# A change to a kernel

A Trainium2 kernel in raw Bass. Each change is traced through the code before it is run; then its result is given, and at the end why.

## The inputs

From the reference program:

~~~python
D_MODEL = 1024
BATCH = 1
SEQ = 512
DEPTH = 2
MIX_WIDTH = D_MODEL
GDN_HEADS = 4
GDN_DK = D_MODEL // 8
GDN_DV = D_MODEL // 8
GDN_CONV = 4
GDN_CHUNK = 64
GDN_QK = GDN_HEADS * GDN_DK
GDN_V = GDN_HEADS * GDN_DV
SC_WIDTH = D_MODEL // 4
SC_CONV = 3
DIFF_HEADS = 4
DIFF_DV = D_MODEL // 16
DIFF_DQK = DIFF_DV // 2
DIFF_QK = DIFF_HEADS * 2 * DIFF_DQK
DIFF_V = DIFF_HEADS * DIFF_DV
ATTN_BLOCK = 128
REL_BUCKETS = 32
REL_MAX_DIST = 128
PEER_HEADS = 8
PEER_KEYS = 128
PEER_EXPERTS = PEER_KEYS * PEER_KEYS
PEER_TOPK = 16
PEER_DKEY = D_MODEL // 4
PEER_BLOCK = 128
EPS = 1e-6
IN_SPLITS = (GDN_QK, GDN_QK, GDN_V, GDN_V, GDN_HEADS, GDN_HEADS,
             SC_WIDTH, SC_WIDTH, SC_WIDTH,
             DIFF_QK, DIFF_QK, DIFF_V)
IN_WIDTH = 2 * GDN_QK + 2 * GDN_V + 2 * GDN_HEADS + 3 * SC_WIDTH + 2 * DIFF_QK + DIFF_V
kernel_name = 'hybrid_gdn_shortconv_diffattn_peer'
_drawn_inputs = setup_inputs
def setup_inputs(seed: int = 0) -> dict:
    key = jax.random.key(seed)
    ks = jax.random.split(key, 20)
    f32 = jnp.float32
    def nrm(k, shape, scale):
        return jax.random.normal(k, shape, f32) * scale
    dt = jnp.exp(jax.random.uniform(ks[6], (DEPTH, GDN_HEADS), f32, math.log(1e-3), math.log(1e-1)))
    return {
        'x': nrm(ks[0], (BATCH, SEQ, D_MODEL), 1.0),
        'rel_bias': nrm(ks[1], (REL_BUCKETS, DIFF_HEADS), 0.5),
        'attn_norm': 1.0 + nrm(ks[2], (DEPTH, D_MODEL), 0.02),
        'w_in': nrm(ks[3], (DEPTH, D_MODEL, IN_WIDTH), D_MODEL ** -0.5),
        'gdn_conv': nrm(ks[4], (DEPTH, GDN_CONV, 2 * GDN_QK + GDN_V), GDN_CONV ** -0.5),
        'gdn_a_log': jnp.log(jax.random.uniform(ks[5], (DEPTH, GDN_HEADS), f32, 1.0, 16.0)),
        'gdn_dt_bias': dt + jnp.log(-jnp.expm1(-dt)),
        'gdn_out_norm': 1.0 + nrm(ks[7], (DEPTH, GDN_DV), 0.02),
        'sc_conv': nrm(ks[8], (DEPTH, SC_CONV, SC_WIDTH), SC_CONV ** -0.5),
        'diff_q_norm': 1.0 + nrm(ks[9], (DEPTH, DIFF_DQK), 0.02),
        'diff_k_norm': 1.0 + nrm(ks[10], (DEPTH, DIFF_DQK), 0.02),
        'diff_lambda': nrm(ks[11], (DEPTH, 4, DIFF_DQK), 0.1),
        'diff_subln': 1.0 + nrm(ks[12], (DEPTH, DIFF_DV), 0.02),
        'w_out': nrm(ks[13], (DEPTH, MIX_WIDTH, D_MODEL), MIX_WIDTH ** -0.5),
        'ffn_norm': 1.0 + nrm(ks[14], (DEPTH, D_MODEL), 0.02),
        'peer_wq': nrm(ks[15], (DEPTH, D_MODEL, PEER_HEADS * PEER_DKEY), D_MODEL ** -0.5),
        'peer_keys': nrm(ks[16], (DEPTH, PEER_HEADS, 2, PEER_KEYS, PEER_DKEY // 2), (PEER_DKEY // 2) ** -0.5),
        'peer_u': nrm(ks[17], (DEPTH, PEER_EXPERTS, D_MODEL), D_MODEL ** -0.5),
        'peer_v': nrm(ks[18], (DEPTH, PEER_EXPERTS, D_MODEL), 0.25),
    }
def setup_inputs(seed=0):
    import zlib
    import numpy as np
    out = dict(_drawn_inputs(seed))
    spreads = {}
    factors = {'gdn_out_norm': 3.085, 'diff_q_norm': 3.234, 'diff_k_norm': 3.213, 'diff_subln': 3.407}
    for name, (base, spread) in spreads.items():
        noise = np.random.default_rng([zlib.crc32(name.encode()), seed]).standard_normal(out[name].shape)
        drawn = base * np.exp(spread * noise) if base else spread * noise
        out[name] = jnp.asarray(drawn.astype(out[name].dtype))
    for name, factor in factors.items():
        out[name] = (out[name] * factor).astype(out[name].dtype)
    return out
~~~

## The kernel

This version passes the check below. Parts that the changes do not touch are left out, as marked.

~~~python
import math
from contextlib import ExitStack
import concourse.bass as bass
import numpy as np
from concourse import mybir
P = 128
D = 1024
SEQ = 512
DEPTH = 2
TILES = SEQ // P
PAIRS = DEPTH * TILES
KC = D // P
# ... lines 13 to 16 left out
IN_W = 3592
C_Z, C_B, C_A, C_SC, C_DQ, C_DV = 1536, 2048, 2052, 2056, 2824, 3336
BLK = IN_W // 8
BUCKETS = 32
# ... lines 21 to 32 left out
LEVELS = 7
WSLOTS = 4
# ... lines 35 to 41 stand in the diff
          + [n for h in range(1, 4) for n in (f"lg{h}0", f"lg{h}1", f"aT{h-1}", f"pv{h-1}")] + ["aT3", "pv3", "zT"]
          + ["op0", "op1", "mT0", "mT1"] + [f"wq{i}" for i in range(4)] + [f"qT{i}" for i in range(4)] + [f"sc{i}" for i in range(4)])
PLAN = ([("n0", 2, 0, 3), ("pj0", 2, 0, 1), ("pj1", 0, 2, 0), ("pj2", 0, 2, 0), ("pj3", 0, 2, 0), ("xT", 0, 1, 0), ("pj4", 0, 1, 0), ("pj5", 0, 1, 0), ("pj6", 0, 1, 0),
# ... lines 45 to 49 left out
def sequence(plan):
    out, n = [], {"V": 0, "U": 0}
    for name, v, u, _ in plan:
        for i in range(max(u, v)):
            for kind, k in (("V", v), ("U", u)):
                if i < k:
                    out.append((name, kind, n[kind]))
# ... lines 57 to 59 left out
SEQ_A, SEQ_TAIL = sequence(PLAN), sequence(TAIL)
PE_TAKES = [rows for _, v, _, rows in PLAN for _ in range(v)]
# ... lines 62 to 73 stand in the diff
    AX = mybir.AxisListType.X
    ctx = ExitStack()
    with ctx:
        def sb(name, cols, dt=f32):
            return ctx.enter_context(nc.sbuf_tensor(name, [P, cols], dt))
        def sem(name):
            return ctx.enter_context(nc.semaphore(name))
        hbuf = sb("hbuf", TILES * D)
        ring = sb("ring", SLOTS * UNIT * D)
        preA, preB = ring[:, 0:8 * D], ring[:, 8 * D:16 * D]
        wring = sb("wring", WSLOTS * 2048)
        nT = sb("nT", D)
        n2A = sb("n2A", D)
        n2U = sb("n2U", D)
        proj = sb("proj", IN_W)
        par = sb("par", P_W)
        state = sb("state", GH * P)
        strip = sb("strip", 4 * STRIP)
        keyT = sb("keyT", 2 * SEQ)
        vcache = sb("vcache", TILES * 256)
        ident = sb("ident", P)
        triu = sb("triu", P)
        ones = sb("ones", P)
        lmask = sb("lmask", LEVELS * P)
        iota16 = sb("iota16", TOPK)
        carry = sb("carry", PAIRS)
        hist = sb("hist", 12 * 3)
        shist = sb("shist", 2 * 2)
        diag = sb("diag", 2 * (UNIT - 1) * P)
# ... lines 103 to 108 stand in the diff
        step_names = ["dve_chain", "act_chain", "var_ready", "sd_ready", "par_loaded", "keys_loaded", "h_copied", "ssq_ready",
                      "normed", "conv_in", "conv_done", "silu_done", "gate_arg", "gate_exp", "gate_ln", "g_ready", "gc_ready",
# ... lines 111 to 117 stand in the diff
        step_sems = list(S.values()) + full + free
        row_in = [sem(f"row{r}") for r in range(SLOTS * UNIT)]
        usedU, usedV, usedVd, idx_ready, idxT_ready = sem("usedU"), sem("usedV_pe"), sem("usedV_dve"), sem("idx_ready"), sem("idxT_ready")
        wrow = [sem(f"weights{i}") for i in range(WSLOTS)]
        w_used = sem("w_used")
# ... lines 123 to 127 left out
        pro_chain, met = sem("pro_chain"), sem("steps_met")
        def v3(ap, b, c):
            return ap.rearrange("p (b c) -> p b c", b=b, c=c)
# ... lines 131 to 133 left out
        def layer(j):
            return j // TILES
        def cut(ap, size, i):
            return ap[:, bass.ds(i * size, size)]
        conv_x, conv_y, sT, xs, tapv = ar[:, 0:1572], ar[:, 1572:3108], ar[:, 3108:3876], ar[:, 3876:4136], ar[:, 4136:5672]
        sq, kb, qhT, khT, kbT, qgT = ar[:, 0:1024], ar[:, 1024:1536], ar[:, 1536:2048], ar[:, 2048:2560], ar[:, 2560:3072], ar[:, 3072:3584]
        et, lt, xm, mxa = ar[:, 3584:4096], ar[:, 4096:4608], ar[:, 4608:5120], ar[:, 5120:5632]
        mxb, tm = ar[:, 0:512], ar[:, 512:1024]
# ... lines 142 to 147 stand in the diff
        scores = proj[:, 0:2048]
        topv, topi, topf = proj[:, 2048:2304], proj[:, 2304:2560].bitcast(u32), proj[:, 2560:2816]
        best, pos, posx = proj[:, 2816:2944], proj[:, 2944:3072].bitcast(u32), proj[:, 3072:3200].bitcast(u32)
        posf, e0, e1 = proj[:, 3200:3328], proj[:, 3328:3456], proj[:, 3456:3584]
        ssq, var, sd, rstd = small[:, 0:16], small[:, 16:32], small[:, 32:48], small[:, 48:64]
# ... lines 153 to 161 left out
        vT = peer_v.rearrange("l e d -> (l e) d")
        def wslot(i, n):
# ... lines 164 to 174 stand in the diff
                for pos, (where, kind, n) in enumerate(seq):
                    if where == name and gathered and not (first and kind == "V" and n < SLOTS):
# ... lines 177 to 188 left out
        def _(sp):
            sp.dma_start(hbuf[:].rearrange("p (t d) -> p t d", t=TILES), x[0].rearrange("(t p) d -> p t d", p=P)).then_inc(pro_load, 16)
            sp.dma_start(preB[0:ROWS_OH, 0:GW], bucket_onehot).then_inc(pro_bias, 16)
            sp.dma_start(preB[0:BUCKETS, 1024:1028], rel_bias).then_inc(pro_bias, 16)
            for l in range(DEPTH):
                o = l * P_W
                for dst, src in ((PG, attn_norm[l]), (PG + D, ffn_norm[l]), (P_ON, gdn_out_norm[l]), (P_QG, diff_q_norm[l]),
                                 (P_QG + 32, diff_k_norm[l]), (P_SUB, diff_subln[l]), (P_NA, gdn_a_log[l]), (P_DT, gdn_dt_bias[l]),
                                 (2 * P_W + l * P - o, diff_lambda[l].rearrange("a b -> (a b)"))):
                    n = src.shape[0]
                    sp.dma_start(preA[:, o + dst:o + dst + n], src.partition_broadcast(P)).then_inc(pro_misc, 16)
# ... lines 200 to 209 stand in the diff
                        src, n, half, b = w_out_d, 512, i % 2, (i - 16) // 2
                    else:
                        src, n, half, b = wq_d, 512, i % 2, (i - 20) // 2
# ... lines 213 to 221 stand in the diff
            sp.wait_ge(out_done, 16)
        @block.gpsimd
        def _(pool):
            n = [0]
            def link(ins):
                n[0] += 1
                ins.then_inc(pro_pool, 1)
                pool.wait_ge(pro_pool, n[0])
            link(nc.gpsimd.memset(ident[:], 0.0))
            link(nc.gpsimd.affine_select(out=ident[:], in_=ident[:], compare_op=ALU.not_equal, fill=1.0, base=0, pattern=[[-1, P]], channel_multiplier=1))
# ... lines 232 to 244 left out
            def gather(t, first, seq, pos):
# ... lines 246 to 264 left out
                for r in range(UNIT):
# ... lines 266 to 270 left out
                    else:
                        table, idx = vT, idxU[:, UNIT * unit_of(n) + r:UNIT * unit_of(n) + r + 1]
# ... lines 273 to 278 stand in the diff
            schedule(pool, step)
            for pos in range(SLOTS):
                gather(PAIRS + 1, False, SEQ_TAIL, pos)
        @block.scalar
# ... lines 283 to 299 stand in the diff
            def root(n):
                roots[0] += 1
                act.wait_ge(S["var_ready"], roots[0])
                nc.scalar.activation(sd[:, 0:n], var[:, 0:n], ACT.Sqrt).then_inc(S["sd_ready"], 1)
            def diags(t, first, q):
                if q >= 2 and not (first and q < SLOTS + 2):
                    act.wait_ge(usedV, pe_count(t, q - 1))
                if q == SLOTS:
                    act.wait_ge(S["coef_ready"], 1)
                for r in range(PE_TAKES[q % NU]):
                    d, kk = (UNIT - 1) * (q % 2) + r, UNIT * unit_of(q) + r
                    nc.scalar.activation(diag[:, d * P:(d + 1) * P], ident[:], ACT.Copy, scale=coefV[:, kk:kk + 1]).then_inc(S["diag_ready"], 1)
            def stage_a(j, mix, u):
# ... lines 313 to 326 stand in the diff
                    empty(f"xT{i}", v3(conv_x, 12, 131)[:, 4 * i:4 * i + 4, 3:131], 512, src=lambda w: v3(w[:], 4, P))
                mix("xT")
                proj_out(4)
                act.wait_ge(S["gate_arg"], 1)
                nc.scalar.activation(beta, proj[:, C_B:C_B + 4], ACT.Sigmoid).then_inc(S["gb_sig"], 1)
                nc.scalar.activation(ga1, ga1, ACT.Exp).then_inc(S["gate_exp"], 1)
                proj_out(5)
# ... lines 334 to 339 stand in the diff
                proj_out(7)
                got("sT0", sT[:, 0:512])
                empty("sT1", sT[:, 512:768], 256)
                mix("conv")
                empty("gcum", small[:, 84:92], 8)
# ... lines 345 to 355 left out
                got("qhT", qhT)
                got("khT", khT)
                got("kbT", kbT)
                got("qgT", qgT)
                mix("X0")
                for m in range(1, LEVELS):
                    mix(f"L{m}")
                    if m == 3:
                        root(16)
                    if m == LEVELS - 1:
                        w = filled("dT")
# ... lines 367 to 373 stand in the diff
                got("vn", vnew)
                got("oo", osb)
                mix("sn")
                root(4)
                for h in range(4):
                    o = h * STRIP + 384
                    jj = j % TILES
                    nc.scalar.activation(win[:, 512 * h:512 * h + 512], strip[:, bass.ds(o - 128 * jj, 512)], ACT.Copy).then_inc(S["window_ready"], 1)
                got("yT", nT[:, 0:512])
# ... lines 383 to 385 left out
                for h in range(4):
                    for m in range(2):
                        act.wait_ge(S["lg_ready"], 2 * h + m + 1)
                        o = ((h % 2) * 2 + m) * 512
                        nc.scalar.activation(lgs[:, o:o + 512], lgs[:, o:o + 512], ACT.Exp, bias=lneg[:, 2 * h + m:2 * h + m + 1],
                                             accum_out=lsum[:, 2 * h + m:2 * h + m + 1]).then_inc(S["exp_ready"], 1)
                    if h:
                        mix(f"at{h}")
                        got(f"aT{h-1}", aTs[:, 512 * ((h - 1) % 2):512 * ((h - 1) % 2) + 512])
                        empty(f"pv{h-1}", od[:, 64 * (h - 1):64 * h], 64)
                got("aT3", aTs[:, 512:1024])
                empty("pv3", od[:, 192:256], 64)
                mix("pv3")
                root(4)
                empty("zT", nT[:, 768:1024], 256)
                mix("op0")
# ... lines 402 to 408 stand in the diff
                    got(f"mT{i}", nT[:, 512 * i:512 * i + 512])
                for i in range(4):
                    mix(f"wq{i}")
                    got(f"wq{i}", proj[:, 512 * i:512 * i + 512])
                for i in range(4):
                    got(f"qT{i}", qTp[:, 512 * i:512 * i + 512])
# ... lines 415 to 421 stand in the diff
                act.wait_ge(S["gates_arg"], 1)
                nc.scalar.activation(best, best, ACT.Exp).then_inc(S["gates_exp"], 1)
                mix("r8")
                mix("r9")
            def gelu():
                act.wait_ge(S["dots_done"], 1)
                nc.scalar.activation(hid[:], hid[:], ACT.Gelu).then_inc(S["gelu_ready"], 1)
# ... lines 429 to 434 stand in the diff
            for h in range(4):
                for q in range(2):
                    i = 2 * h + q
                    act.wait_ge(pro_pe, i + 1)
                    nc.scalar.activation(preB[:, 4096 + 512 * i:4096 + 512 * i + 512], work[i % 4][:], ACT.Copy).then_inc(pro_act, 1)
            act.wait_ge(pro_act, 8)
            for h in range(4):
                act.dma_start(strip_scr[h], preB[:, 4096 + h * GW:4096 + (h + 1) * GW]).then_inc(pro_scr, 16)
            for i in range(8):
                act.wait_ge(pro_pe, 9 + i)
                nc.scalar.activation(ar[:, 1024 + 512 * i:1536 + 512 * i], work[i % 4][:], ACT.Copy).then_inc(pro_keyT, 1)
# ... lines 446 to 453 left out
            for l in range(DEPTH):
                act.dma_start(par_scr[l], preA[:, l * P_W:(l + 1) * P_W]).then_inc(pro_scr, 16)
                act.dma_start(keys_scr[l], ar[:, 1024 + 2048 * l:1024 + 2048 * (l + 1)]).then_inc(pro_scr, 16)
            act.wait_ge(pro_scr, 128)
            for h in range(4):
                src = strip_scr[h].rearrange("p n -> (p n)")[127:127 + P * (GW - 1)].rearrange("(p n) -> p n", n=GW - 1)[:, 0:STRIP]
                act.dma_start(strip[:, h * STRIP:(h + 1) * STRIP], src).then_inc(pro_scr, 16)
            act.dma_start(par[:], par_scr[0]).then_inc(pro_scr, 16)
            act.wait_ge(pro_scr, 208)
            act.drain().then_inc(act_end, 1)
# ... lines 464 to 469 stand in the diff
                else:
                    mix("last_n")
                    gelu()
                    mix("last_v")
                finish(t + 1, a)
            schedule(act, step)
            for q in range(SLOTS):
                diags(PAIRS + 1, False, q)
# ... lines 478 to 491 stand in the diff
                for i, s in enumerate(blocks):
                    ins = nc.tensor.transpose(w[:, i * P:(i + 1) * P], s, ident[:])
                filled(name, ins)
            def blocks(ap, n):
                return [ap[:, i * P:(i + 1) * P] for i in range(n)]
            def heads(name, pairs):
                w = fill(name)
                for i, (l, r) in enumerate(pairs):
                    ins = nc.tensor.matmul(w[:, i * P:(i + 1) * P], l, r, start=True, stop=True)
                filled(name, ins)
            def rows_v(t, first, q, pos):
                m = unit_of(q)
                if m == 0 and not first:
                    pe.wait_ge(S["acc_read"], 1)
                for r in range(PE_TAKES[q]):
                    d, s = (UNIT - 1) * (q % 2) + r, UNIT * (pos % SLOTS) + r
                    pe.wait_ge(S["diag_ready"], PE_DONE[q] + r + 1 - (PE_DONE[SLOTS] if first else 0))
                    pe.wait_ge(row_in[s], row_count(t, pos))
                    for c in range(2):
# ... lines 511 to 543 stand in the diff
                pe.wait_ge(S["g_ready"], 1)
                w = fill("gcum")
                nc.tensor.matmul(w[:, 0:4], triu[:], g, start=True, stop=True)
                filled("gcum", nc.tensor.matmul(w[:, 4:8], ones[:], g, start=True, stop=True))
                pe.wait_ge(S["g_ready"], 2)
                heads("grow", [(gbc[:, h * P:(h + 1) * P], triu[:]) for h in range(GH)])
                pe.wait_ge(S["silu_done"], 1)
                for i in range(3):
                    flip(f"cN{i}", blocks(conv_y[:, 512 * i:512 * i + 512], 4))
# ... lines 553 to 591 left out
                for h in range(GH):
                    s = slice(h * P, (h + 1) * P)
                    nc.tensor.matmul(w[:, s], ttm[:, s], vb[:, s], start=True, stop=False)
                    ins = nc.tensor.matmul(w[:, s], nwT[:, s], state[:, s], start=False, stop=True)
# ... lines 596 to 599 left out
                for h in range(GH):
                    s = slice(h * P, (h + 1) * P)
                    nc.tensor.matmul(w[:, s], qgT[:, s], state[:, s], start=True, stop=False)
                    ins = nc.tensor.matmul(w[:, s], et[:, s], vnew[:, s], start=False, stop=True)
# ... lines 604 to 614 left out
                def values(h):
# ... lines 616 to 620 left out
                    for kt in range(TILES):
                        ins = nc.tensor.matmul(w[:, 0:64], aTs[:, 512 * (h % 2) + kt * P:512 * (h % 2) + (kt + 1) * P],
# ... lines 623 to 626 left out
                flip("yT", blocks(osb, 4))
# ... lines 628 to 635 left out
                flip("zT", blocks(od, 2))
                out_of("yT")
# ... lines 638 to 652 stand in the diff
                    flip(f"qT{i}", blocks(proj[:, 512 * i:512 * i + 512], 4))
                out_of("qT3")
                pe.wait_ge(S["keys_loaded"], 16)
                for i in range(4):
                    out_of(f"qT{i}")
# ... lines 658 to 672 left out
            for i in range(8):
# ... lines 674 to 676 left out
                for a in range(4):
                    b = 4 * i + a
                    ins = nc.tensor.transpose(work[i % 4][:, a * P:(a + 1) * P], wring[:, b * P:(b + 1) * P], ident[:])
                ins.then_inc(pro_pe, 1)
            for b in range(12):
                nc.tensor.transpose(work[4][:, b * 8:(b + 1) * 8], preB[0:8, 2048 + b * P:2048 + (b + 1) * P], ident[0:8, 0:8])
            for b in range(2):
                ins = nc.tensor.transpose(work[4][:, 128 + b * 8:134 + b * 8], preA[0:6, 5120 + b * P:5120 + (b + 1) * P], ident[0:6, 0:6])
            ins.then_inc(pro_pe, 1)
            pe.drain().then_inc(pe_end, 1)
# ... lines 687 to 692 stand in the diff
                else:
                    mix("last_n")
                    mix("last_v")
                pe.drain().then_inc(pe_end, 1)
                pe.wait_ge(step_go, t + 2)
                pe.sem_inc(met, 1)
            schedule(pe, step)
            for q in range(SLOTS):
                rows_v(PAIRS + 1, False, q, q)
        @block.vector
        def _(dve):
            count = {}
            V = nc.vector
            def link(ins, signal="dve_chain"):
                if isinstance(signal, str):
                    count[signal] = count.get(signal, 0) + 1
                    signal = (S[signal], count[signal])
# ... lines 710 to 723 stand in the diff
                V.tensor_scalar(var[:, 0:n], ssq[:, 0:n], 1.0 / width, EPS, ALU.mult, ALU.add).then_inc(S["var_ready"], 1)
                roots[0] += 1
                dve.wait_ge(S["sd_ready"], roots[0])
                link(V.reciprocal(rstd[:, 0:n], sd[:, 0:n]))
            def squares(tmp, ap, n, w):
                link(V.tensor_tensor(tmp, ap, ap, ALU.mult))
                link(V.tensor_reduce(ssq[:, 0:n], v3(tmp, n, w), AX, ALU.add))
            def dots(t, m, pos):
                for r in range(UNIT):
# ... lines 733 to 735 left out
                    V.tensor_tensor_reduce(out=rw, in0=rw, in1=n2U[:], scale=1.0, scalar=0.0, op0=ALU.mult, op1=ALU.add,
                                           accum_out=hid[:, kk:kk + 1]).then_inc(usedU, 1)
# ... lines 738 to 747 left out
            def top16(n, w, src, vals, inds, mix, r):
                for part in range(2):
                    o = 8 * part
                    for i in range(n):
                        ins = V.max(out=vals[:, 16 * i + o:16 * i + o + 8], in_=src[:, w * i:w * i + w])
                    link(ins)
                    mix(f"r{r + 3 * part}")
                    for i in range(n):
                        ins = V.max_index(out=inds[:, 16 * i + o:16 * i + o + 8], in_max=vals[:, 16 * i + o:16 * i + o + 8], in_values=src[:, w * i:w * i + w])
                    link(ins)
                    if part == 0:
                        mix(f"r{r + 1}")
                    if part == 0:
                        for i in range(n):
                            ins = V.match_replace(out=src[:, w * i:w * i + w], in_to_replace=vals[:, 16 * i:16 * i + 8],
                                                  in_values=src[:, w * i:w * i + w], imm_value=-3e38)
                        link(ins)
# ... lines 765 to 780 stand in the diff
                        sums_in(j)
                for i in range(3):
                    emptied(f"xT{i}")
                cw = v3(par[:, P_CW:P_CW + 48], 12, TAPS)
                def tap(t):
                    link(V.tensor_tensor(t3, x3[:, :, t:t + P], rep(cw[:, :, t], 2, P), ALU.mult))
                    link(V.tensor_tensor(y3, y3, t3, ALU.add), "conv_done" if t == TAPS - 1 else "dve_chain")
                link(V.tensor_tensor(y3, x3[:, :, 0:P], rep(cw[:, :, 0], 2, P), ALU.mult))
# ... lines 789 to 795 stand in the diff
                tap(2)
                mix("pj5")
# ... lines 798 to 803 left out
                link(V.tensor_tensor(g, g, par[:, P_NA:P_NA + 4], ALU.mult), "g_ready")
# ... lines 805 to 833 left out
                dve.wait_ge(S["gb_sig"], 1)
# ... lines 835 to 855 left out
                w, fr = filled("X0")
                link(V.tensor_tensor(v3(tm, 4, P), rep(ident[:], 1, 4), v3(w[:], 4, P), ALU.subtract), fr)
                filled("qgT")
                link(V.tensor_tensor(v3(ttm, 4, P), rep(ident[:], 1, 4), v3(mxa, 4, P), ALU.subtract), "TT_ready")
                dqk = proj[:, C_DQ:C_DQ + 512]
                for m in range(1, LEVELS):
                    if m + 1 < LEVELS:
# ... lines 863 to 868 stand in the diff
                        link(V.tensor_tensor(v3(dqk, 16, 32), v3(dqk, 16, 32), rep(rstd[:, 0:16], 2, 32), ALU.mult))
                        d4 = dqk.rearrange("p (a b c) -> p a b c", a=2, b=8)
                        link(V.tensor_tensor(d4, d4, rep(v3(par[:, P_QG:P_QG + 64], 2, 32), 2, 8), ALU.mult), "dqk_ready")
                    if m < LEVELS - 1:
                        w, fr = filled(f"D{m}")
                        link(V.tensor_tensor(tm, tm, w[:], ALU.subtract), fr)
                    w, fr = filled(f"DT{m}")
                    link(V.tensor_tensor(ttm, ttm, w[:], ALU.subtract), fr)
                mix("vn")
                w, fr = filled("sn")
# ... lines 879 to 920 left out
                for h in range(4):
                    emptied(f"pv{h}")
                squares(odsq, od, 4, 64)
                root(4, 64)
                link(V.tensor_tensor(v3(od, 4, 64), v3(od, 4, 64), rep(rstd[:, 0:4], 2, 64), ALU.mult))
                link(V.tensor_tensor(v3(od, 4, 64), v3(od, 4, 64), rep(par[:, P_SUB:P_SUB + 64], 1, 4), ALU.mult), "yd_ready")
                for i in range(2):
                    mix(f"op{i}")
                    w, fr = filled(f"op{i}", j)
# ... lines 930 to 936 stand in the diff
                for i in range(4):
                    mix(f"wq{i}")
                mix("sc")
                for i in range(4):
                    emptied(f"sc{i}")
# ... lines 942 to 973 left out
                    link(V.tensor_tensor(hh, hh, acc[i][:], ALU.add), "acc_read" if i else "dve_chain")
            def dots_out():
                dve.drain().then_inc(S["dots_done"], 1)
                V.tensor_copy(idxT[:], idxU[:, K - SLOTS * UNIT:K]).then_inc(idxT_ready, 1)
            def coefs():
                dve.wait_ge(S["gelu_ready"], 1)
                link(V.tensor_tensor(coefV[:], hid[:], gateU[:], ALU.mult), "coef_ready")
            def meet(t, first=False):
# ... lines 982 to 986 left out
                for s in step_sems:
# ... lines 988 to 993 stand in the diff
                if a:
                    stage_a(t, mix, gathered, first)
                    if gathered:
                        dve.wait_ge(usedV, pe_count(t, NU))
                        dve.sem_inc(met, 1)
                    V.tensor_copy(idxU[:], idxA[:]).then_inc(idx_ready, 1)
                    link(V.tensor_copy(n2U[:], n2A[:]))
                    link(V.tensor_copy(gateU[:], gateA[:]))
                else:
                    mix("last_n")
                    sums_in(t)
                    mix("last_u")
                    dots_out()
                    coefs()
                    mix("last_v")
                meet(t)
            n = [0]
            def plink(ins):
                n[0] += 1
                ins.then_inc(pro_chain, 1)
# ... lines 1014 to 1061 left out
def _bucket_onehot():
    half = BUCKETS // 2
# ... lines 1064 to 1072 left out
def kernel(**inputs):
    import numpy as _np
    import concourse.bacc as _bacc
    from concourse import mybir as _mybir
    from concourse.bass_utils import run_bass_kernel_spmd as _run
    nc = _bacc.Bacc("TRN2", target_bir_lowering=False, num_devices=1)
    arrays, args = {}, []
    for name in _INS + ["bucket_onehot"]:
        a = _np.ascontiguousarray(inputs[name] if name in inputs else _bucket_onehot())
        arrays[f"in_{name}"] = a
        args.append(nc.dram_tensor(f"in_{name}", a.shape, _mybir.dt.from_np(a.dtype), kind="ExternalInput").ap())
    args.append(nc.dram_tensor("out_0", (1, SEQ, D), _mybir.dt.float32, kind="ExternalOutput").ap())
# ... lines 1085 to 1090 stand in the diff
~~~

## The check

Each version is built for the chip and then run in the instruction-level simulator with its race detector on. The run must end, and the outputs must be finite and agree with the reference within bounds. A version can fail by a data race, a semaphore race, a deadlock, NaN or inf, wrong values, a read of memory that it has not written, or a refusal by the build. The simulator fills memory that was never written with NaN and refuses most reads of bytes that still belong to an earlier tile.

## Change 1, to the kernel above

~~~diff
--- before.py
+++ after.py
@@ -35,7 +35,10 @@
 W_ITEMS = 28
 PG, P_CW, P_SW, P_ON, P_QG, P_SUB, P_NA, P_DT, P_LAM, P_OFF = 0, 2048, 2096, 2102, 2230, 2294, 2358, 2362, 2366, 2367
 P_W = 2368
-GROUPS = (["nT0", "nT1"] + [f"pj{b}" for b in range(4)] + ["xT0", "xT1", "xT2"] + [f"pj{b}" for b in range(4, 8)] + ["sT0", "sT1", "gcum", "grow"]
+PROJ = {"solo": (["nT0", "nT1"] + [f"pj{b}" for b in range(4)], [f"pj{b}" for b in range(4, 8)]),
+        "lead": (["nT0", "nT1", "kT0", "kT1"] + [f"{n}{b}" for b in range(4) for n in ("pj", "pk")], [f"{n}{b}" for b in range(4, 8) for n in ("pj", "pk")]),
+        "follow": ([], [])}
+MIXERS = (["sT0", "sT1", "gcum", "grow"]
           + ["cN0", "cN1", "cN2", "qhT", "khT", "kbT", "kk", "qk", "qgT", "X0"]
           + [f"{n}{m}" for m in range(1, LEVELS - 1) for n in ("X", "D", "DT")] + ["dT", "X6", "DT6"]
           + ["wT", "vn", "oo", "sn", "lg00", "lg01", "yT"]
@@ -62,12 +65,18 @@
 PE_DONE = [sum(PE_TAKES[:q]) for q in range(NU + 1)]
 DVE_DONE = [UNIT * q - PE_DONE[q] for q in range(NU + 1)]
 BANKS = 6
-BANK = {n: (i % BANKS, i // BANKS + 1) for i, n in enumerate(GROUPS)}
-PRODUCTS = {**{f"pj{b}": 2 * b for b in range(8)}, **{f"op{b}": 16 + 2 * b for b in range(2)}, **{f"wq{b}": 20 + 2 * b for b in range(4)}}
-FULL = {n: sum(BANK[m][0] == BANK[n][0] and m not in PRODUCTS for m in GROUPS[:i + 1]) for i, n in enumerate(GROUPS)}
+TAIL_PRODUCTS = {**{f"op{b}": 16 + 2 * b for b in range(2)}, **{f"wq{b}": 20 + 2 * b for b in range(4)}}
+PRODUCTS = {"solo": {**{f"pj{b}": 2 * b for b in range(8)}, **TAIL_PRODUCTS}, "lead": {**{f"pk{b}": 2 * b for b in range(8)}, **TAIL_PRODUCTS},
+            "follow": TAIL_PRODUCTS}
+FIRST_ITEM = {"solo": 0, "lead": 0, "follow": 16}
+BANK, FULL = {}, {}
+for _mode, (_a, _b) in PROJ.items():
+    _g = _a + ["xT0", "xT1", "xT2"] + _b + MIXERS
+    BANK[_mode] = {n: (i % BANKS, i // BANKS + 1) for i, n in enumerate(_g)}
+    FULL[_mode] = {n: sum(i % BANKS == k % BANKS and m not in PRODUCTS[_mode] for k, m in enumerate(_g[:i + 1])) for i, n in enumerate(_g)}
 def build(nc, x, rel_bias, attn_norm, w_in, gdn_conv, gdn_a_log, gdn_dt_bias, gdn_out_norm, sc_conv, diff_q_norm,
           diff_k_norm, diff_lambda, diff_subln, w_out, ffn_norm, peer_wq, peer_keys, peer_u, peer_v,
-          bucket_onehot, out, strip_scr, keys_scr, par_scr):
+          bucket_onehot, out, strip_scr, keys_scr, par_scr, proj_scr):
     f32, i32, u32 = mybir.dt.float32, mybir.dt.int32, mybir.dt.uint32
     ALU = mybir.AluOpType
     ACT = mybir.ActivationFunctionType
@@ -103,6 +112,7 @@
         idxA, idxU, idxT = sb("idxA", K, i32), sb("idxU", K, i32), sb("idxT", SLOTS * UNIT, i32)
         gateA, gateU, hid, coefV = (sb(n, K) for n in ("gateA", "gateU", "hid", "coefV"))
         small = sb("small", 192)
+        spare = sb("spare", BLK)
         ar = sb("arena", 5672)
         work = [ctx.enter_context(nc.psum_tensor(f"work{b}", [P, 512], f32)) for b in range(BANKS)]
         acc = [ctx.enter_context(nc.psum_tensor(f"acc{b}", [P, 512], f32)) for b in range(2)]
@@ -111,7 +121,7 @@
                       "eg_ready", "et_arg", "et_ready", "qk_scaled", "kb_ready", "qg_ready", "kd_ready", "mx_ready", "TT_ready",
                       "at_ready", "wT_negated", "state_ready", "z_silu", "y_ready", "ysc_ready", "dqk_ready", "kv_stored", "window_ready",
                       "lg_ready", "exp_ready", "attn_ready", "yd_ready", "gates_arg", "gates_exp",
-                      "diag_ready", "dots_done", "gelu_ready", "coef_ready", "acc_read", "gb_sig"]
+                      "diag_ready", "dots_done", "gelu_ready", "coef_ready", "acc_read", "gb_sig", "stashed0", "stashed1", "stashed2", "proj_loaded"]
         S = {n: sem(n) for n in step_names}
         full = [sem(f"bank_full{b}") for b in range(BANKS)]
         free = [sem(f"bank_free{b}") for b in range(BANKS)]
@@ -142,6 +152,7 @@
         ttm = proj[:, 0:512]
         gbc, nwT, vnew, osb = proj[:, 0:512], kbT, xm, mxa
         qn, kn, vb = proj[:, 0:512], proj[:, 512:1024], proj[:, 1024:1536]
+        nTk = ar[:, 3108:4132]
         win, lgs, aTs, qTa, dsq = ar[:, 0:2048], ar[:, 2048:4096], ar[:, 4096:5120], n2A[:, 0:256], n2A[:, 256:768]
         od, odsq = proj[:, 0:256], proj[:, 256:512]
         keysT, qTp, cand, onehot, junk = ar[:, 0:2048], ar[:, 2048:4096], ar[:, 0:2048], ar[:, 2048:4096], ar[:, 4096:5120]
@@ -164,11 +175,18 @@
             s = (i % WSLOTS) * 2048
             return wring[:, s:s + 4 * n].rearrange("p (k n) -> p k n", k=4)
         def schedule(eng, step):
-            step(0, True, False)
-            step(1, True, True, True)
-            with eng.Fori(2, PAIRS) as t:
-                step(t, True, True)
-            step(PAIRS, False, True)
+            step(0, "solo", False)
+            step(1, "solo", True, True)
+            with eng.Fori(2, PAIRS - 1, 2) as t:
+                step(t, "lead", True)
+                step(t + 1, "follow", True)
+            step(PAIRS, None, True)
+        def items_before(t, mode):
+            if mode == "solo":
+                return W_ITEMS * t
+            both = 2 * W_ITEMS - FIRST_ITEM["follow"]
+            return both // 2 * (t - int(mode == "follow")) + (2 * W_ITEMS - both) + (W_ITEMS if mode == "follow" else 0)
+        mode = ["solo"]
         def mixer(a, gathered, first, unit_u, unit_v):
             seq = SEQ_A if a else SEQ_TAIL
             def mix(name):
@@ -200,10 +218,10 @@
             sp.dma_start(preB[0:8, 2048:2048 + 1536], gdn_conv.rearrange("l t c -> (l t) c")).then_inc(pro_misc, 16)
             sp.dma_start(preA[0:6, 5120:5376], sc_conv.rearrange("l t c -> (l t) c")).then_inc(pro_misc, 16)
             sp.dma_start(v3(wring[:, 0:4096], 32, P), peer_keys.rearrange("l h p n d -> n (l h p) d")).then_inc(pro_key, 16)
-            def weights(j, first):
-                for i in range(W_ITEMS):
+            def weights(j, mode, first=False):
+                for i in range(FIRST_ITEM[mode], W_ITEMS):
                     if not (first and i < WSLOTS):
-                        sp.wait_ge(w_used, W_ITEMS * j + (i - WSLOTS + 1))
+                        sp.wait_ge(w_used, items_before(j, mode) + (i - FIRST_ITEM[mode] - WSLOTS + 1))
                     if i < 16:
                         src, n, half, b = w_in_d, BLK, i % 2, i // 2
                     elif i < 20:
@@ -213,9 +231,11 @@
                     sp.dma_start(wslot(i, n), src[bass.ds(layer(j), 1), :, 4 * half:4 * half + 4, n * b:n * b + n].rearrange("o p k n -> p (o k) n")
                                  ).then_inc(wrow[i % WSLOTS], 16)
             sp.wait_ge(pro_keyT, 8)
-            weights(0, True)
-            with sp.Fori(1, PAIRS) as j:
-                weights(j, False)
+            weights(0, "solo", True)
+            weights(1, "solo")
+            with sp.Fori(2, PAIRS - 1, 2) as j:
+                weights(j, "lead")
+                weights(j + 1, "follow")
             out_d = out[0].rearrange("(t p) d -> p t d", p=P)
             sp.wait_ge(out_ready, 1)
             sp.dma_start(out_d, hbuf[:].rearrange("p (t d) -> p t d", t=TILES)).then_inc(out_done, 16)
@@ -273,6 +293,7 @@
                     nc.gpsimd.indirect_dma_start(ring[:, s * D:(s + 1) * D], None, table,
                                                  bass.IndirectOffsetOnAxis(ap=idx, axis=0)).then_inc(row_in[s], 16)
             def step(t, a, gathered, first=False):
+                mode[0] = a
                 if gathered:
                     for pos in range(2 * NU):
                         gather(t, first, SEQ_A if a else SEQ_TAIL, pos)
@@ -283,17 +304,17 @@
         def _(act):
             now = [0]
             def filled(name):
-                b, o = BANK[name]
-                if name in PRODUCTS:
-                    act.wait_ge(w_used, W_ITEMS * now[0] + PRODUCTS[name] + 2)
+                b, o = BANK[mode[0]][name]
+                if name in PRODUCTS[mode[0]]:
+                    act.wait_ge(w_used, items_before(now[0], mode[0]) + PRODUCTS[mode[0]][name] - FIRST_ITEM[mode[0]] + 2)
                 else:
-                    act.wait_ge(full[b], FULL[name])
+                    act.wait_ge(full[b], FULL[mode[0]][name])
                 return work[b]
             def empty(name, dst, cols, scale=None, src=None):
                 w = filled(name)
                 s = w[:, 0:cols] if src is None else src(w)
                 kw = {} if scale is None else {"scale": scale}
-                nc.scalar.activation(dst, s, ACT.Copy, **kw).then_inc(free[BANK[name][0]], 1)
+                nc.scalar.activation(dst, s, ACT.Copy, **kw).then_inc(free[BANK[mode[0]][name][0]], 1)
             def got(name, dst):
                 empty(name, dst, 512)
             roots = [0]
@@ -313,14 +334,35 @@
                 now[0] = j
                 roots[0] = 0
                 mix("n0")
-                act.wait_ge(S["h_copied"], 1)
-                nc.scalar.activation(proj[:, 1024:2048], proj[:, 0:1024], ACT.Square, accum_out=ssq[:, 0:1]).then_inc(S["ssq_ready"], 1)
-                root(1)
-                for i in range(2):
-                    got(f"nT{i}", nT[:, 512 * i:512 * i + 512])
+                lead, follow = mode[0] == "lead", mode[0] == "follow"
+                if follow:
+                    act.dma_start(proj[:], proj_scr).then_inc(S["proj_loaded"], 16)
+                else:
+                    act.wait_ge(S["h_copied"], 1)
+                    nc.scalar.activation(proj[:, 1024:2048], proj[:, 0:1024], ACT.Square, accum_out=ssq[:, 0:1]).then_inc(S["ssq_ready"], 1)
+                    root(1)
+                if lead:
+                    act.wait_ge(S["h_copied"], 2)
+                    nc.scalar.activation(proj[:, 2048:3072], n2A[:], ACT.Square, accum_out=ssq[:, 0:1]).then_inc(S["ssq_ready"], 1)
+                    root(1)
+                if not follow:
+                    for i in range(2):
+                        got(f"nT{i}", nT[:, 512 * i:512 * i + 512])
+                if lead:
+                    for i in range(2):
+                        got(f"kT{i}", nTk[:, 512 * i:512 * i + 512])
                 def proj_out(b):
                     mix(f"pj{b}")
+                    if follow:
+                        return
                     empty(f"pj{b}", proj[:, b * BLK:(b + 1) * BLK], BLK)
+                    if lead:
+                        if b >= 3:
+                            act.wait_ge(S[f"stashed{b % 3}"], 16 * (b // 3))
+                        place = (n2A[:, 0:BLK], n2A[:, BLK:2 * BLK], spare[:])[b % 3]
+                        empty(f"pk{b}", place, BLK)
+                        act.wait_ge(free[BANK["lead"][f"pk{b}"][0]], BANK["lead"][f"pk{b}"][1])
+                        act.dma_start(proj_scr[:, b * BLK:(b + 1) * BLK], place).then_inc(S[f"stashed{b % 3}"], 16)
                 for b in range(4):
                     proj_out(b)
                 for i in range(3):
@@ -334,6 +376,8 @@
                 act.wait_ge(S["gate_arg"], 2)
                 nc.scalar.activation(ga2, ga1, ACT.Ln).then_inc(S["gate_ln"], 1)
                 proj_out(6)
+                if follow:
+                    act.wait_ge(S["proj_loaded"], 16)
                 act.wait_ge(S["conv_done"], 1)
                 nc.scalar.activation(conv_y, conv_y, ACT.Silu).then_inc(S["silu_done"], 1)
                 nc.scalar.activation(proj[:, C_Z:C_Z + 512], proj[:, C_Z:C_Z + 512], ACT.Silu).then_inc(S["z_silu"], 1)
@@ -367,7 +411,7 @@
                         jj = j % TILES
                         nc.scalar.activation(qTa, w[:, 0:256], ACT.Copy)
                         kdst = v3(keyT[:], 2, SEQ)[:, :, bass.ds(jj * P, P)]
-                        nc.scalar.activation(kdst, v3(w[:, 256:512], 2, P), ACT.Copy).then_inc(free[BANK["dT"][0]], 1)
+                        nc.scalar.activation(kdst, v3(w[:, 256:512], 2, P), ACT.Copy).then_inc(free[BANK[mode[0]]["dT"][0]], 1)
                         nc.scalar.activation(vcache[:, bass.ds(jj * 256, 256)], proj[:, C_DV:C_DV + 256], ACT.Copy).then_inc(S["kv_stored"], 1)
                     got(f"X{m}", xm)
                 empty("wT", nwT, 512, scale=-1.0)
@@ -402,7 +446,7 @@
                 mix("op1")
                 act.wait_ge(S["lg_ready"], 8)
                 act.dma_start(keysT, keys_scr[bass.ds(layer(j), 1)].rearrange("o p n -> p (o n)")).then_inc(S["keys_loaded"], 16)
-                act.wait_ge(S["h_copied"], 2)
+                act.wait_ge(S["h_copied"], {"solo": 2, "lead": 3, "follow": 1}[mode[0]])
                 nc.scalar.activation(junk, n2A[:], ACT.Square, accum_out=ssq[:, 0:1]).then_inc(S["ssq_ready"], 1)
                 root(1)
                 for i in range(2):
@@ -415,7 +459,7 @@
                 for i in range(4):
                     got(f"sc{i}", scores[:, 512 * i:512 * i + 512])
                 mix("sc")
-                act.wait_ge(S["normed"], 2)
+                act.wait_ge(S["normed"], {"solo": 2, "lead": 3, "follow": 1}[mode[0]])
                 act.dma_start(par[:], par_scr[bass.ds((layer(j + 1)) % DEPTH, 1)].rearrange("o p n -> p (o n)")).then_inc(S["par_loaded"], 16)
                 for i in range(1, 8):
                     mix(f"r{i}")
@@ -429,6 +473,9 @@
             def finish(t, a):
                 if a:
                     act.wait_ge(S["par_loaded"], 16)
+                if a == "lead":
+                    for i in range(3):
+                        act.wait_ge(S[f"stashed{i}"], 16 * ((8 - i + 2) // 3))
                 act.drain().then_inc(act_end, 1)
                 act.wait_ge(step_go, t + 1)
                 act.sem_inc(met, 1)
@@ -464,6 +511,7 @@
             act.wait_ge(step_go, 1)
             act.sem_inc(met, 1)
             def step(t, a, gathered, first=False):
+                mode[0] = a
                 mix = mixer(a, gathered, first, lambda m, pos: None, lambda q, pos: diags(t, first, q))
                 if a:
                     stage_a(t, mix, gathered)
@@ -478,14 +526,14 @@
         @block.tensor
         def _(pe):
             def fill(name):
-                b, o = BANK[name]
+                b, o = BANK[mode[0]][name]
                 if o > 1:
                     pe.wait_ge(free[b], o - 1)
                 return work[b]
             def filled(name, ins):
-                ins.then_inc(full[BANK[name][0]], 1)
+                ins.then_inc(full[BANK[mode[0]][name][0]], 1)
             def out_of(name):
-                b, o = BANK[name]
+                b, o = BANK[mode[0]][name]
                 pe.wait_ge(free[b], o)
             def flip(name, blocks, cols=P):
                 w = fill(name)
@@ -511,33 +559,48 @@
                         ins = nc.tensor.matmul(acc[c][:], diag[:, d * P:(d + 1) * P], ring[:, s * D + 512 * c:s * D + 512 * c + 512],
                                                start=(m == 0 and r == 0), stop=(m == NU - 1 and r == PE_TAKES[q] - 1))
                     ins.then_inc(usedV, 1)
-            def product(j, name, i0, n):
-                w = fill(name)
-                for half in range(2):
-                    i = i0 + half
-                    pe.wait_ge(wrow[i % WSLOTS], 16 * (W_ITEMS // WSLOTS) * j + 16 * (i // WSLOTS + 1))
-                    for k in range(4):
-                        kc = 4 * half + k
-                        ins = nc.tensor.matmul(w[:, 0:n], nT[:, kc * P:(kc + 1) * P], wslot(i, n)[:, k, :], start=(kc == 0), stop=(kc == 7))
-                    ins.then_inc(w_used, 1)
+            def product(j, names, i0, n):
+                for name, left in zip(names, (nT, nTk)):
+                    w = fill(name)
+                    for half in range(2):
+                        i = i0 + half
+                        pe.wait_ge(wrow[i % WSLOTS], 16 // WSLOTS * items_before(j, mode[0]) + 16 * ((i - FIRST_ITEM[mode[0]]) // WSLOTS + 1))
+                        for k in range(4):
+                            kc = 4 * half + k
+                            ins = nc.tensor.matmul(w[:, 0:n], left[:, kc * P:(kc + 1) * P], wslot(i, n)[:, k, :], start=(kc == 0), stop=(kc == 7))
+                        if name == names[-1]:
+                            ins.then_inc(w_used, 1)
+                    if name != names[-1]:
+                        filled(name, ins)
             def stage_a(j, mix):
                 mix("n0")
-                pe.wait_ge(S["normed"], 1)
-                for i in range(2):
-                    flip(f"nT{i}", blocks(proj[:, 512 * i:512 * i + 512], 4))
-                for i in range(2):
-                    out_of(f"nT{i}")
+                lead, follow = mode[0] == "lead", mode[0] == "follow"
+                if follow:
+                    pe.wait_ge(S["proj_loaded"], 16)
+                else:
+                    pe.wait_ge(S["normed"], 1)
+                    for i in range(2):
+                        flip(f"nT{i}", blocks(proj[:, 512 * i:512 * i + 512], 4))
+                if lead:
+                    pe.wait_ge(S["normed"], 2)
+                    for i in range(2):
+                        flip(f"kT{i}", blocks(n2A[:, 512 * i:512 * i + 512], 4))
+                for n in {"solo": ("nT0", "nT1"), "lead": ("nT0", "nT1", "kT0", "kT1"), "follow": ()}[mode[0]]:
+                    out_of(n)
                 for b in range(8):
-                    product(j, f"pj{b}", 2 * b, BLK)
+                    if not follow:
+                        product(j, (f"pj{b}", f"pk{b}") if lead else (f"pj{b}",), 2 * b, BLK)
                     mix(f"pj{b}")
                     if b == 3:
-                        for i in range(4):
-                            out_of(f"pj{i}")
+                        if not follow:
+                            for i in range(4):
+                                out_of(f"pj{i}")
                         for i in range(3):
                             flip(f"xT{i}", blocks(proj[:, 512 * i:512 * i + 512], 4))
                         mix("xT")
-                for b in range(4, 8):
-                    out_of(f"pj{b}")
+                if not follow:
+                    for b in range(4, 8):
+                        out_of(f"pj{b}")
                 flip("sT0", blocks(proj[:, C_SC:C_SC + 512], 4))
                 flip("sT1", blocks(proj[:, C_SC + 512:C_SC + 768], 2))
                 mix("conv")
@@ -638,15 +701,15 @@
                 out_of("zT")
                 pe.wait_ge(S["ysc_ready"], 1)
                 for i in range(2):
-                    product(j, f"op{i}", 16 + 2 * i, 512)
+                    product(j, (f"op{i}",), 16 + 2 * i, 512)
                     mix(f"op{i}")
-                pe.wait_ge(S["normed"], 2)
+                pe.wait_ge(S["normed"], {"solo": 2, "lead": 3, "follow": 1}[mode[0]])
                 for i in range(2):
                     flip(f"mT{i}", blocks(n2A[:, 512 * i:512 * i + 512], 4))
                 for i in range(2):
                     out_of(f"mT{i}")
                 for i in range(4):
-                    product(j, f"wq{i}", 20 + 2 * i, 512)
+                    product(j, (f"wq{i}",), 20 + 2 * i, 512)
                     mix(f"wq{i}")
                 for i in range(4):
                     out_of(f"wq{i}")
@@ -687,6 +750,7 @@
             pe.wait_ge(step_go, 1)
             pe.sem_inc(met, 1)
             def step(t, a, gathered, first=False):
+                mode[0] = a
                 mix = mixer(a, gathered, first, lambda m, pos: None, lambda q, pos: rows_v(t, first, q, pos))
                 if a:
                     stage_a(t, mix)
@@ -710,14 +774,14 @@
                 ins.then_inc(signal[0], 1)
                 dve.wait_ge(*signal)
             def filled(name, j=None):
-                b, o = BANK[name]
-                if name in PRODUCTS:
-                    dve.wait_ge(w_used, W_ITEMS * j + PRODUCTS[name] + 2)
+                b, o = BANK[mode[0]][name]
+                if name in PRODUCTS[mode[0]]:
+                    dve.wait_ge(w_used, items_before(j, mode[0]) + PRODUCTS[mode[0]][name] - FIRST_ITEM[mode[0]] + 2)
                 else:
-                    dve.wait_ge(full[b], FULL[name])
+                    dve.wait_ge(full[b], FULL[mode[0]][name])
                 return work[b], (free[b], o)
             def emptied(name):
-                b, o = BANK[name]
+                b, o = BANK[mode[0]][name]
                 dve.wait_ge(free[b], o)
             roots = [0]
             def root(n, width):
@@ -765,16 +829,25 @@
                         mix(f"r{r + 2}")
             def stage_a(j, mix, u, first):
                 jj = j % TILES
-                link(V.tensor_copy(proj[:, 0:1024], cut(hbuf, D, jj)), "h_copied")
+                lead, follow = mode[0] == "lead", mode[0] == "follow"
+                if not follow:
+                    link(V.tensor_copy(proj[:, 0:1024], cut(hbuf, D, jj)), "h_copied")
                 mix("n0")
                 V.tensor_copy(ccur, cut(carry, 1, j))
                 V.tensor_copy(coff, par[:, P_OFF:P_OFF + 1])
                 x3, y3, t3 = v3(conv_x, 12, 131), v3(conv_y, 12, P), v3(tapv, 12, P)
                 link(V.tensor_copy(x3[:, :, 0:3], v3(hist[:], 12, 3)))
-                dve.wait_ge(S["ssq_ready"], 1)
-                root(1, D)
-                V.scalar_tensor_tensor(out=proj[:, 0:1024], in0=proj[:, 0:1024], scalar=rstd[:, 0:1], in1=par[:, PG:PG + D],
-                                       op0=ALU.mult, op1=ALU.mult).then_inc(S["normed"], 1)
+                if not follow:
+                    dve.wait_ge(S["ssq_ready"], 1)
+                    root(1, D)
+                    V.scalar_tensor_tensor(out=proj[:, 0:1024], in0=proj[:, 0:1024], scalar=rstd[:, 0:1], in1=par[:, PG:PG + D],
+                                           op0=ALU.mult, op1=ALU.mult).then_inc(S["normed"], 1)
+                if lead:
+                    link(V.tensor_copy(n2A[:], cut(hbuf, D, (j + 1) % TILES)), "h_copied")
+                    dve.wait_ge(S["ssq_ready"], 2)
+                    root(1, D)
+                    V.scalar_tensor_tensor(out=n2A[:], in0=n2A[:], scalar=rstd[:, 0:1], in1=par[:, PG:PG + D],
+                                           op0=ALU.mult, op1=ALU.mult).then_inc(S["normed"], 1)
                 for b in range(4):
                     mix(f"pj{b}")
                     if u and not first and b == 0:
@@ -789,7 +862,10 @@
                 tap(1)
                 mix("xT")
                 mix("pj4")
-                emptied("pj4")
+                if follow:
+                    dve.wait_ge(S["proj_loaded"], 16)
+                else:
+                    emptied("pj4")
                 link(V.tensor_tensor(xa, proj[:, C_A:C_A + 4], par[:, P_DT:P_DT + 4], ALU.add))
                 link(V.tensor_scalar(ga1, xa, -1.0, None, ALU.mult))
                 link(V.tensor_tensor(ga1, ga1, xa, ALU.min), "gate_arg")
@@ -863,6 +939,9 @@
                         level(m + 1)
                     mix(f"L{m}")
                     if m == 2:
+                        if lead:
+                            for i in range(3):
+                                dve.wait_ge(S[f"stashed{i}"], 16 * ((8 - i + 2) // 3))
                         squares(dsq, dqk, 16, 32)
                     if m == 3:
                         root(16, 32)
@@ -930,7 +1009,7 @@
                     hh = hbuf[:, bass.ds(jj * D + 512 * i, 512)]
                     link(V.tensor_tensor(hh, hh, w[:], ALU.add), fr)
                 link(V.tensor_copy(n2A[:], cut(hbuf, D, jj)), "h_copied")
-                dve.wait_ge(S["ssq_ready"], 2)
+                dve.wait_ge(S["ssq_ready"], {"solo": 2, "lead": 3, "follow": 1}[mode[0]])
                 root(1, D)
                 link(V.scalar_tensor_tensor(out=n2A[:], in0=n2A[:], scalar=rstd[:, 0:1], in1=par[:, PG + D:PG + 2 * D],
                                             op0=ALU.mult, op1=ALU.mult), "normed")
@@ -988,6 +1067,7 @@
                     dve.sem_clear(s)
                 dve.sem_inc(step_go, 1)
             def step(t, a, gathered, first=False):
+                mode[0] = a
                 count.clear()
                 roots[0] = 0
                 mix = mixer(a, gathered, first, lambda m, pos: dots(t, m, pos), lambda q, pos: row_v(t, first, q, pos))
@@ -1085,6 +1165,7 @@
     args.append(nc.dram_tensor("strip_scr", (4, P, GW), _mybir.dt.float32).ap())
     args.append(nc.dram_tensor("keys_scr", (DEPTH, P, 2048), _mybir.dt.float32).ap())
     args.append(nc.dram_tensor("par_scr", (DEPTH, P, P_W), _mybir.dt.float32).ap())
+    args.append(nc.dram_tensor("proj_scr", (P, IN_W), _mybir.dt.float32).ap())
     build(nc, *args)
     r = _run(nc, [arrays], core_ids=[0])
     return r.results[0]["out_0"]
~~~

### Trace

1. Hunks in order.
- Tables: `BANK`, `FULL`, `PRODUCTS` become per mode (solo, lead, follow); `FIRST_ITEM` added.
- `build` gains `proj_scr` (DRAM 128 x 3592); SBUF `spare` (449 columns); semaphores `stashed0..2`, `proj_loaded`; `nTk = ar[:, 3108:4132]`.
- `schedule` runs 0 and 1 solo, then pairs (2,3), (4,5), (6,7), then the tail with mode `None`; `items_before` counts weight items.
- SP: a follow loads only items 16 to 27.
- ACT: a lead squares, flips and projects a second tile, stashing through `n2A`/`spare`; a follow reloads `proj`. Expected `h_copied` and `normed` values change.
- PE: `product` runs one or two tiles per weight slot. DVE: second normalisation in a lead, waits on `stashed*` and `proj_loaded`.

2. Does `items_before` match? `both` = 56-16 = 40. Lead t=2: 20*2+16 = 56 = 2*28. Follow t=3: 20*2+16+28 = 84. Lead 4: 96 = 84+12. Lead 6: 136; follow 7: 164, end 176. Each value divides by 4, and item 16 is slot 0, so `16 // WSLOTS * items_before` is 16 times the earlier loads of each slot: 224 at t=2, 336 at t=3, 384 at t=4. SP at follow 3, i=16 waits `w_used` >= 84-3 = 81, which is the last user of slot 0 (item 80 overall). These agree.

3. Can a slot be refilled between the two products of a lead? `w_used` rises only under `if name == names[-1]`, after the second tile's half. Matmuls complete in program order, as the Trainium skill's TensorE page states, so both tiles' reads are finished. Both halves of a block occupy two of four slots, so the pj pass needs no release before the pk pass. No cycle there.

4. Lead banks: nT0..kT1 at 0..3, pj0 4, pk0 5, pj1 0, pk1 1, pj2 2, pk2 3, pj3 4, pk3 5, xT 0 to 2, pj4 3, pk4 4, pj5 5, pk5 0, pj6 1, pk6 2, pj7 3, pk7 4, sT0 5, sT1 0. PE fills in that order, and ACT empties pj then pk in that order. `pj3` (o=2) needs pj0 freed; ACT frees pj0 after `mix("pj0")`. That mix needs `usedV` of rows from n0, already issued by PE. sT0 has o=4 and needs pj5 freed (o=3). `FULL` for sT1 counts nT0, pj1, xT0, sT1 = 4; pk5 gives no `full`, as `product` signals only the first name. pk waits on `w_used` base+2b+2, which follows its last matmul. Banks close.

5. Follow: `_g` starts at xT0 and has no pj entries. PE, ACT and DVE skip pj fills, `out_of` and empties, and DVE replaces `emptied("pj4")` by the `proj_loaded` wait. Mixing calls remain, so the interleave is equal on all engines. Mode `None` in the tail: the printed tail calls use no `BANK`.

6. Second normalisation in a lead. DVE increments `h_copied` to 1, then 2 after `link(V.tensor_copy(n2A...` . Could ACT overwrite `ssq` before DVE reads it? ACT runs `root(1)` first, which waits `var_ready` 1, incremented by the DVE read of `ssq`. Could `sd` be overwritten before `reciprocal`? The second `var_ready` comes after the linked reciprocal. Could `rstd` change under the first scalar_tensor_tensor? A linked DVE copy lies between, and VectorE is in order. The in-place `n2A` write waits `ssq_ready` 2, so ACT has read it. PE flips on `normed` 2.

7. `link(..., "normed")` counts only linked increments, so its own wait is for 1 while the value goes to 3 in a lead. That wait is weak, but is anything close behind reading `n2A` on DVE? ACT and PE wait for 3, and DVE's own `n2U` copy follows sc, r and gate stages that depend on those. It closes.

8. Is tile (t+1)%4 final at lead t? `idxU` is handed over at the end of step t, V rows run in step t+1 with four units left for step t+2 (n0 and pj0 hold 2+2), and `sums_in` there updates tile t. Lead 4 needs tile 1 of pair 1, summed in step 3. Lead 6 needs tile 3 of pair 3, summed in step 5. Lead 2 takes tile 3, untouched input. Layers of (2,3), (4,5), (6,7) are equal, so `par[:, PG...]` is right. Values hold.

9. Stash. `place` for b%3=0 and 1 lies in `n2A` 0:449 and 449:898. PE's kT reads of `n2A` ended before pk0, since PE waits `out_of("kT*")` first. Before the DMA, `act.wait_ge(free[...])` waits for the copy into `place`. Reuse waits: b=3,4,5 for 16; b=6,7 for 32; each semaphore has at most one DMA in flight, so the DMA page's warning about shared semaphores does not bite. Finals: (10//3, 9//3, 8//3) = 3, 3, 2, i.e. 48, 48, 32, matching b=0,3,6; 1,4,7; 2,5.

10. Who overwrites `n2A` after pk7? `dsq` = `n2A[:, 256:768]` at m=2, guarded by the three DVE waits. `qTa` = `n2A[:, 0:256]` is written by ACT at m=6 without its own wait on 48. But it uses `filled("dT")`, whose flip of normalised dqk follows `dqk_ready`, which follows those DVE waits. Ordered through PE.

11. `proj_scr`: ACT's `finish` waits for all three finals before `act_end`, and the follow's reload is issued after `step_go`. The reload overwrites `proj`, whose earlier users ended at the meeting. PE and DVE wait `proj_loaded` 16. ACT's sigmoid reads `proj[:, C_B...]` before its explicit wait, yet `gate_arg` 1 follows DVE's wait. The next lead's stash comes after the follow's meeting. Clears come after every waiter has ended, and the DMAs have reached their full counts.

12. Arena: `nTk` 3108:4132 misses `conv_y` (ends 3108), `conv_x` and `tapv` (from 4136). It overlaps `sT` and `xs`. `sT0` is copied after its `full`, behind all pk7 matmuls. The history write into `xs` stands in a left-out part; printed DVE lines up to `tap(2)` do not touch it. This stays the one unverified overlap.

13. Space in columns, with UNIT=4, SLOTS=4 (PLAN's takes of 3, V lag of 4), STRIP=896, K=128 inferred: hbuf 4096, ring 16384, wring 8192, nT/n2A/n2U 3072, proj 3592, par 2368, state 512, strip 3584, keyT and vcache 2048, ident/triu/ones 384, lmask 896, small tables 64, diag 768, idx 272, gates 512, small 192, spare 449, arena 5672. Total 53057, or 212228 bytes against about 208 KiB. About 600 bytes remain, enough for small padding. It fits narrowly.

14. Operands: ACT reads PSUM and writes SBUF fp32; both new DMAs are SBUF/DRAM from the ACT queue, legal. VectorE's new ops have SBUF operands starting at partition 0.

15. Weighing: no fault is reached on the printed lines. The remaining risks are the `xs` history write and the SBUF margin. The riskiest new access is the reuse of `n2A` as staging, closed by `dve.wait_ge(S[f"stashed{i}"], ...)` at m=2. The forecast is that the version passes.

Verdict before the run: it passes the check (chance of passing: 80 in 100).

### Result

The version passed the check.

## Why change 1 passed

A near version failed with a semaphore race:

~~~text
SemaphoreRace: Activation (I-5370) waits for semaphore $147 stashed >= 16, which can be met by Activation (I-5349) (incremented it to 16) and also by Activation (I-5365) (incremented it to 48): on hardware the wait may pass after either.
~~~

From that version to this one:

~~~diff
--- before.py
+++ after.py
@@ -122,5 +122,5 @@
                       "at_ready", "wT_negated", "state_ready", "z_silu", "y_ready", "ysc_ready", "dqk_ready", "kv_stored", "window_ready",
                       "lg_ready", "exp_ready", "attn_ready", "yd_ready", "gates_arg", "gates_exp",
-                      "diag_ready", "dots_done", "gelu_ready", "coef_ready", "acc_read", "gb_sig", "stashed", "proj_loaded"]
+                      "diag_ready", "dots_done", "gelu_ready", "coef_ready", "acc_read", "gb_sig", "stashed0", "stashed1", "stashed2", "proj_loaded"]
         S = {n: sem(n) for n in step_names}
         full = [sem(f"bank_full{b}") for b in range(BANKS)]
@@ -359,9 +359,9 @@
                     if lead:
                         if b >= 3:
-                            act.wait_ge(S["stashed"], 16 * (b - 2))
+                            act.wait_ge(S[f"stashed{b % 3}"], 16 * (b // 3))
                         place = (n2A[:, 0:BLK], n2A[:, BLK:2 * BLK], spare[:])[b % 3]
                         empty(f"pk{b}", place, BLK)
                         act.wait_ge(free[BANK["lead"][f"pk{b}"][0]], BANK["lead"][f"pk{b}"][1])
-                        act.dma_start(proj_scr[:, b * BLK:(b + 1) * BLK], place).then_inc(S["stashed"], 16)
+                        act.dma_start(proj_scr[:, b * BLK:(b + 1) * BLK], place).then_inc(S[f"stashed{b % 3}"], 16)
                 for b in range(4):
                     proj_out(b)
@@ -475,5 +475,6 @@
                     act.wait_ge(S["par_loaded"], 16)
                 if a == "lead":
-                    act.wait_ge(S["stashed"], 16 * 8)
+                    for i in range(3):
+                        act.wait_ge(S[f"stashed{i}"], 16 * ((8 - i + 2) // 3))
                 act.drain().then_inc(act_end, 1)
                 act.wait_ge(step_go, t + 1)
@@ -940,5 +941,6 @@
                     if m == 2:
                         if lead:
-                            dve.wait_ge(S["stashed"], 16 * 8)
+                            for i in range(3):
+                                dve.wait_ge(S[f"stashed{i}"], 16 * ((8 - i + 2) // 3))
                         squares(dsq, dqk, 16, 32)
                     if m == 3:
~~~

Three stash DMAs can be in flight at once, and `place` is reused after every third block. The easiest break is refilling `n2A` or `spare` while the DMA that reads it still runs. `act.wait_ge(S[f"stashed{b % 3}"], 16 * (b // 3))` prevents it. Each of the three places has its own semaphore. Blocks 3, 4 and 5 wait for 16, blocks 6 and 7 for 32, and each semaphore has one DMA in flight.

The near version put all eight on `stashed`. At `b = 3` it waited for 16 while the DMAs of blocks 0, 1 and 2 could all be pending. The message says that this wait can be met by I-5349, which brought the count to 16, and by I-5365, which brought it to 48. These are likely blocks 0 and 2. The wait did not name the DMA that reads the place being refilled. The deciding rule comes from the message, and the Trainium skill's DMA page agrees: DMAs sharing a semaphore can fill a count with each other's partial completions. That the near version would corrupt `proj_scr` on a chip is not run.

DVE waits for 48, 48 and 32 before `squares(dsq, dqk, 16, 32)` overwrites `n2A`, and `finish` waits for the same totals before the follow step reloads `proj_scr`.

The trace in hindsight. The forecast was right. Step 9 decided it: one semaphore for each place, one DMA in flight on each, and finals 48, 48 and 32. The near version's message confirms that this was the real hazard. One line of step 1 is loose: it gives ACT the flip and the projection of the second tile, while PE does both in `flip` and `product` and ACT squares, empties the banks and stashes. Nothing later rests on it. The item counts (56, 84, 96, 136, 164, 176), the lead banks and the 212228 bytes recount as written. Step 10 leaned on a PE wait for `dqk_ready` that is not printed. Step 12 left the `xs` history write open, and step 13 inferred UNIT, SLOTS, STRIP and K. The pass settles, for the checker only, that the `nTk` overlap is ordered and that the buffers fit.

To carry over. When a change rotates DMAs through several staging places, check that each place has its own completion semaphore (a shared one is safe only where each increment that a wait did not count is ordered after that wait or after the increments that it counted), and that every reuse and final wait equals 16 (what each DMA here adds) times the number of DMAs issued on it since it was last cleared.
